# A change to a kernel

A Trainium2 kernel in raw Bass. Each change is traced through the code before it is run; then its result is given, and at the end why.

## The inputs

From the reference program:

~~~python
D_MODEL = 2048
BATCH = 1
SEQ = 512
DEPTH = 1
HEAD_DIM = 64
N_Q_HEADS = 16
N_KV_HEADS = 4
Q_PER_KV = N_Q_HEADS // N_KV_HEADS
ATTN_WIDTH = N_Q_HEADS * HEAD_DIM
KV_WIDTH = N_KV_HEADS * HEAD_DIM
WINDOW = 128
BLOCK = 128
ROPE_THETA = 500000.0
ROT_DIM = HEAD_DIM // 4
CONV_WIDTH = D_MODEL // 2
CONV_K = 3
N_MEM = 256
X_HEADS = 4
X_HEAD_DIM = 128
X_WIDTH = X_HEADS * X_HEAD_DIM
D_FF = -(-8 * D_MODEL // (3 * 256)) * 256
IN_SIZES = (ATTN_WIDTH, KV_WIDTH, KV_WIDTH, CONV_WIDTH, CONV_WIDTH, CONV_WIDTH, D_MODEL, D_MODEL)
IN_WIDTH = sum(IN_SIZES)
EPS = 1e-6
kernel_name = "hybrid_swa_sink_shortconv_gated_merge"
_drawn_inputs = setup_inputs
def setup_inputs(seed: int = 0) -> dict:
    key = jax.random.key(seed)
    ks = jax.random.split(key, 20)
    f32 = jnp.float32
    def nrm(k, shape, scale):
        return jax.random.normal(k, shape, f32) * scale
    L, D = DEPTH, D_MODEL
    return {
        "x": nrm(ks[0], (BATCH, SEQ, D), 1.0),
        "mem": nrm(ks[1], (BATCH, N_MEM, D), 1.0),
        "g_mix": 1.0 + nrm(ks[2], (L, D), 0.02),
        "w_in": nrm(ks[3], (L, D, IN_WIDTH), D ** -0.5),
        "conv_w": nrm(ks[4], (L, CONV_K, CONV_WIDTH), CONV_K ** -0.5),
        "sinks": nrm(ks[5], (L, N_Q_HEADS), 0.5),
        "w_attn_o": nrm(ks[6], (L, ATTN_WIDTH, D), ATTN_WIDTH ** -0.5),
        "w_conv_o": nrm(ks[7], (L, CONV_WIDTH, D), CONV_WIDTH ** -0.5),
        "w_out": nrm(ks[8], (L, D, D), D ** -0.5),
        "g_xattn": 1.0 + nrm(ks[9], (L, D), 0.02),
        "g_mem": 1.0 + nrm(ks[10], (L, D), 0.02),
        "w_xq": nrm(ks[11], (L, D, X_WIDTH), D ** -0.5),
        "w_xkv": nrm(ks[12], (L, D, 2 * X_WIDTH), D ** -0.5),
        "w_xo": nrm(ks[13], (L, X_WIDTH, D), X_WIDTH ** -0.5),
        "g_ffn": 1.0 + nrm(ks[14], (L, D), 0.02),
        "w_gate_up": nrm(ks[15], (L, D, 2 * D_FF), D ** -0.5),
        "w_down": nrm(ks[16], (L, D_FF, D), D_FF ** -0.5),
        "g_final": 1.0 + nrm(ks[17], (D,), 0.02),
    }
def setup_inputs(seed=0):
    import zlib
    import numpy as np
    out = dict(_drawn_inputs(seed))
    spreads = {}
    factors = {'g_mix': 2.914,
     'sinks': 64.0,
     'g_xattn': 8.0,
     'g_mem': 8.0,
     'g_ffn': 14.119,
     'g_final': 7.987}
    for name, (base, spread) in spreads.items():
        noise = np.random.default_rng([zlib.crc32(name.encode()), seed]).standard_normal(out[name].shape)
        drawn = base * np.exp(spread * noise) if base else spread * noise
        out[name] = __import__('jax').numpy.asarray(drawn.astype(out[name].dtype))
    for name, factor in factors.items():
        out[name] = (out[name] * factor).astype(out[name].dtype)
    return out
~~~

## The kernel

This version passes the check below. Parts that the changes do not touch are left out, as marked.

~~~python
from contextlib import ExitStack
import numpy as np
import concourse.bass as bass
from concourse import mybir
F32 = mybir.dt.float32
F32R = mybir.dt.float32r
ACT = mybir.ActivationFunctionType
ALU = mybir.AluOpType
P = 128
D = 2048
SEQ = 512
NMEM = 256
KT = D // P
TT = SEQ // P
MT = NMEM // P
HD = 64
NQ = 16
NKV = 4
PAIRS = NQ // 2
ROT = HD // 4
HALF = ROT // 2
THETA = 500000.0
CONV = D // 2
CT = CONV // P
TAPS = 3
XH = 4
XHD = 128
FF = -(-8 * D // (3 * 256)) * 256
FG = FF // 512
EPS = 1e-6
NEG = -3.0e38
# ... lines 32 to 38 left out
B_QKV = 0
B_CONV = B_QKV + 3 * KT
B_MERGE = B_CONV + 6 * KT
MERGE_BLOCKS = 2 * KT + 2 * CT
B_WOUT = B_MERGE + 4 * MERGE_BLOCKS
B_XQ = B_WOUT + 4 * KT
B_XK = B_XQ + KT
B_XV = B_XK + KT
B_XO = B_XV + KT
B_G0 = B_XO + 4 * XH
B_U0 = B_G0 + KT
B_FFN = B_U0 + KT
FFN_BLOCKS = 3 * KT
B_LAST = B_FFN + (FG - 1) * FFN_BLOCKS
G_QKV = 0
G_CONV = 3
G_MERGE = 9
G_WOUT = G_MERGE + 16
G_XQ = G_WOUT + 4
G_XK = G_XQ + 1
G_XV = G_XK + 1
G_XO = G_XV + 1
G_G0 = G_XO + 4
G_U0 = G_G0 + 1
G_FFN = G_U0 + 1
G_LAST = G_FFN + 6 * (FG - 1)
RAW = 4
SPL = 4
XUNITS = XH * TT
UNITS = PAIRS * TT
def x_units(k):
    first = [(3 * max(b - 1, 0) + 1) // 2 for b in (k, k + 1)]
    return range(min(first[0], XUNITS), min(first[1], XUNITS)) if k >= 1 else range(0)
def rope_table():
    inv = (THETA ** (-np.arange(0, ROT, 2, dtype=np.float32) / np.float32(ROT))).astype(np.float32)
    ang = np.arange(SEQ, dtype=np.float32)[:, None] * inv[None, :]
    return np.concatenate([np.cos(ang), np.sin(ang)], axis=1).astype(np.float32)
def build(nc, x, mem, g_mix, w_in, conv_w, sinks, w_attn_o, w_conv_o, w_out, g_xattn, g_mem,
          w_xq, w_xkv, w_xo, g_ffn, w_gate_up, w_down, g_final, rope, out):
    with ExitStack() as ctx:
        def sem(name):
            return ctx.enter_context(nc.semaphore(name))
        KB = 1024
        base = -(-nc.sbuf_base // 32) * 32
        size = 200 * KB + 7552
        ctx.enter_context(nc.sbuf_tensor("arena", [P, size + base - nc.sbuf_base], mybir.dt.uint8))
        def at(name, off, shape, dt=F32):
            return nc.alloc_sbuf_tensor_at(name, shape, dt, offset=base + off)
# ... lines 87 to 107 left out
        mem_t = at("mem_t", 128 * KB, [P, KT, 2, NMEM], F32R)
        xo_t = at("xo_t", 128 * KB, [P, XH, 2, SEQ], F32R)
        xq_t = at("xq_t", 160 * KB, [P, XH, SEQ])
        kx = at("kx", 168 * KB, [P, XH, NMEM])
        vx = at("vx", 172 * KB, [P, MT, XH * XHD])
        px = at("px", 176 * KB, [P, XUNITS, NMEM])
        act_t = at("act_t", 144 * KB, [P, 4, 2, SEQ], F32R)
# ... lines 115 to 117 left out
        tile4 = at("tile4", 192 * KB, [P, 4, SEQ])
        pt_x = at("pt_x", 96 * KB, [P, XH, MT, SEQ])
        o = 200 * KB
        rbc = at("rbc", o, [P, SEQ]); o += 2 * KB
# ... lines 122 to 143 left out
        bank = [ctx.enter_context(nc.psum_tensor(f"bank{i}", [P, 512], F32)) for i in range(8)]
        A, B = bank[0:4], bank[4:8]
        def banks(g):
            if g < G_MERGE:
                return B if g >= G_CONV or g == 1 else A
            return A if g % 2 else B
# ... lines 150 to 228 left out
            def load(n0, per, i, c, w, row, col):
                n = n0 + c
                free = 2 * (n - RAW) + 2
                if i is None:
                    if n >= RAW:
                        sp.wait_ge(s_lo, free)
                    src = w[row:row + 256, col:col + 512].rearrange("(b p) n -> p b n", p=P)
                    sp.dma_start(raw[:, n % RAW, :, :], src).then_inc(s_raw[n % RAW], 16)
                else:
                    need = sp.to_reg(i * (2 * per) + free)
                    src = w[bass.ds(row, 256), bass.ds(col, 512)].rearrange("(b p) n -> p b n", p=P)
                    sp.dma_start(raw[:, n % RAW, :, :], src).wait_op(s_lo, need, "sem-ge").then_inc(s_raw[n % RAW], 16)
# ... lines 241 to 305 left out
        def _(pe):
            def wait_block(b0, per, i, k):
                pe.wait_ge(s_lo, b0 + k + 1 + (i * per if i is not None else 0))
# ... lines 309 to 322 left out
            def rows(bk, k, n, hi, lo, tiles, inc, wait_bank=None):
                s = k % SPL
                for j in range(tiles):
                    if k == 0 and wait_bank:
                        wait_bank(j)
                    c = slice(j * P, (j + 1) * P)
                    pe.matmul(bk[j][:, :], hi[:, c], w_hi[:, s, :], start=(k == 0), stop=False)
                    pe.matmul(bk[j][:, :], hi[:, c], w_lo[:, s, :], start=False, stop=False)
                    mm = pe.matmul(bk[j][:, :], lo[:, c], w_hi[:, s, :], start=False, stop=(k == n - 1))
                    if k == n - 1:
                        mm.then_inc(s_done, inc)
                if k < n - 1:
                    mm.then_inc(s_used, 1)
            def freed(g, per=0, i=None):
                return lambda j: pe.wait_ge(s_freed, 4 * (g - 2) + j + 1 + (i * per if i is not None else 0))
            def square_sums(bk, n):
                pe.wait_ge(s_sqa, n)
                for t in range(TT):
                    mm = pe.matmul(bk[:, t:t + 1], ssq[:, t * P:(t + 1) * P], ones[:, 0:1], start=True, stop=True)
                mm.then_inc(s_sum, 1)
            def broadcast_rstd(bk, n):
                pe.wait_ge(s_rcol, n)
                for t in range(TT):
                    mm = pe.matmul(bk[:, t * P:(t + 1) * P], rcol[:, t:t + 1].to_broadcast([P, P]), ident[:, :],
                                   start=True, stop=True)
                mm.then_inc(s_rT, 1)
# ... lines 349 to 364 left out
            def qkv_transposes(g, t):
                pe.wait_ge(s_stage, 4 * g + t + 1)
                src = stage[:, t, :, :].rearrange("p h d -> p (h d)") if g < 2 else kdup[:, t, :, :, :].rearrange("p h a d -> p (h a d)")
                for q in range(4):
                    mm = pe.transpose(banks(g)[t][:, q * P:(q + 1) * P], src[:, q * P:(q + 1) * P], ident[:, :])
                mm.then_inc(s_tr, 1)
# ... lines 371 to 385 left out
            def scores(u):
                p, n = divmod(u, TT)
                c0 = 0 if n else P
                pe.wait_ge(s_qkv, 12)
                if u:
                    pe.wait_ge(s_sm, u)
                for e in range(2):
                    r = slice(HD * e, HD * e + HD)
                    mm = pe.matmul((S0, S1)[e][:, c0:256], q_t[r, p, n * P:(n + 1) * P],
                                   k_t[r, p // 2, (n - 1) * P + c0:(n + 1) * P], start=True, stop=True)
                mm.then_inc(s_s, 1)
            def probs_transposes(u):
                n = u % TT
                pe.wait_ge(s_p, u + 1)
                if u:
                    pe.wait_ge(s_pts, u)
                else:
                    pe.wait_ge(s_qkv, 12)
                for c in range(0 if n else 1, 2):
                    for e in range(2):
                        mm = pe.transpose(PT[:, (2 * c + e) * P:(2 * c + e + 1) * P],
                                          probs[:, u % 3, e, c * P:(c + 1) * P], ident[:, :])
                mm.then_inc(s_pT, 1)
            def heads(u):
                p, n = divmod(u, TT)
                pe.wait_ge(s_pts, u + 1)
                if u:
                    pe.wait_ge(s_olo, u)
                for c in range(0 if n else 1, 2):
                    mm = pe.matmul(O[:, 0:256], v_d[:, n - 1 + c, p // 2, :, :].rearrange("p a d -> p (a d)"),
                                   pt_s[:, c, :, :].rearrange("p e q -> p (e q)"), start=(c == 0 or n == 0), stop=(c == 1))
                mm.then_inc(s_o, 1)
            for g in range(6):
                for k in range(KT):
                    wait_block(B_CONV + KT * g, 0, None, k)
                    if g == 0 and k == 0:
                        pe.wait_ge(s_qkv, 8)
                    def wb(j):
                        if g:
                            pe.wait_ge(s_freed, 4 * (G_CONV + g - 1) + j + 1)
                    columns(B, k, KT, h_hi[:, k, :], h_lo[:, k, :], wait_bank=wb)
                    if g == 0 and 6 <= k < 10:
                        qkv_transposes(2, k - 6)
                    slot = KT // 2 * g + k // 2
                    if k % 2 == 0:
                        if 0 <= slot - 11 < UNITS:
                            heads(slot - 11)
                    else:
                        if 0 <= slot - 7 < UNITS:
                            scores(slot - 7)
                        if 0 <= slot - 9 < UNITS:
                            probs_transposes(slot - 9)
            pe.wait_ge(s_olo, UNITS)
            with pe.Fori(0, 4) as i:
                b, g = B_MERGE, G_MERGE
                for kind in range(4):
                    n = KT if kind % 2 == 0 else CT
                    for k in range(n):
                        wait_block(b, MERGE_BLOCKS, i, k)
                        if kind % 2 == 0:
                            hi, lo = h_hi[:, k, :], h_lo[:, k, :]
                        else:
                            if kind == 1:
                                pe.wait_ge(s_clo, k + 1)
                            src = conv_t if kind == 1 else attn_t
                            hi, lo = src[:, k, 0, :], src[:, k, 1, :]
                        columns(banks(g), k, n, hi, lo, wait_bank=freed(g, 16, i))
                    b += n
                    g += 1
            with pe.Fori(0, 2) as i:
                for c in range(2):
                    for k in range(KT):
                        wait_block(B_WOUT + KT * c, 2 * KT, i, k)
                        pe.wait_ge(s_mlo, k + 1)
                        columns(banks(G_WOUT + c), k, KT, mrg_t[:, k, 0, :], mrg_t[:, k, 1, :],
                                wait_bank=freed(G_WOUT + c, 8, i))
            for k in range(KT):
                wait_block(B_XQ, 0, None, k)
                pe.wait_ge(s_hlo, k + 1)
                columns(banks(G_XQ), k, KT, h_hi[:, k, :], h_lo[:, k, :], wait_bank=freed(G_XQ))
                if k == 9:
                    square_sums(B[0], KT)
                if k == 12:
                    broadcast_rstd(B[0], 2)
                if 10 <= k < 14:
                    for m in range(2 * (k - 10), 2 * (k - 10) + 2):
                        kg, t = divmod(m, MT)
                        if m == 0:
                            pe.wait_ge(s_mn, MT)
                        if m >= 3:
                            pe.wait_ge(s_mtlo, m - 2)
                        for q in range(4):
                            mm = pe.transpose(B[1 + m % 3][:, q * P:(q + 1) * P],
                                              mem_n[:, t, (4 * kg + q) * P:(4 * kg + q + 1) * P], ident[:, :])
                        mm.then_inc(s_mT, 1)
            for k in range(KT):
                wait_block(B_XK, 0, None, k)
                if k == 0:
                    pe.wait_ge(s_mtlo, 8)
                    pe.wait_ge(s_rbc, 2)
                columns(banks(G_XK), k, KT, mem_t[:, k, 0, :], mem_t[:, k, 1, :], width=NMEM)
            def x_scores(u):
                h, t = divmod(u, TT)
                if u == 0:
                    pe.wait_ge(s_freed, 4 * G_XK + 4)
                if u >= 4:
                    pe.wait_ge(s_xe, u - 3)
                pe.matmul(B[u % 4][:, 0:NMEM], xq_t[:, h, t * P:(t + 1) * P], kx[:, h, :],
                          start=True, stop=True).then_inc(s_xs, 1)
            def x_transposes(h):
                for c in range(MT):
                    if h:
                        pe.wait_ge(s_xpt, 2 * (h - 1) + c + 1)
                    else:
                        pe.wait_ge(s_freed, 4 * G_XQ + 3 + c)
                    for t in range(TT):
                        pe.wait_ge(s_xp, TT * h + t + 1)
                        mm = pe.transpose(A[2 + c][:, t * P:(t + 1) * P], px[:, TT * h + t, c * P:(c + 1) * P], ident[:, :])
                    mm.then_inc(s_xpT, 1)
            for k in range(KT):
                wait_block(B_XV, 0, None, k)
                rows(banks(G_XV), k, KT, mem_t[:, k, 0, :], mem_t[:, k, 1, :], MT, 2, wait_bank=freed(G_XV))
                for u in x_units(k):
                    x_scores(u)
                for u in x_units(k - 3):
                    if u % TT == TT - 1:
                        x_transposes(u // TT)
            for h in range(XH):
                if h == 0:
                    pe.wait_ge(s_freed, 4 * G_XV + 4)
                pe.wait_ge(s_xpt, 2 * h + 2)
                for c in range(MT):
                    mm = pe.matmul(B[h][:, :], vx[:, c, h * XHD:(h + 1) * XHD], pt_x[:, h, c, :],
                                   start=(c == 0), stop=(c == MT - 1))
                mm.then_inc(s_xoo, 1)
            for c in range(4):
                for k in range(XH):
                    wait_block(B_XO + XH * c, 0, None, k)
                    pe.wait_ge(s_xolo, k + 1)
                    def wb(j):
                        if c == 0:
                            pe.wait_ge(s_xolo, j + 1)
                        if c >= 2:
                            pe.wait_ge(s_freed, 4 * (G_XO + c - 2) + j + 1)
                    columns(banks(G_XO + c), k, XH, xo_t[:, k, 0, :], xo_t[:, k, 1, :], wait_bank=wb)
            def hidden(g, b, per_g, per_b, i, norm=False):
                for k in range(KT):
                    wait_block(b, per_b, i, k)
                    if norm:
                        pe.wait_ge(s_hlo, KT + k + 1)
                    columns(banks(g), k, KT, h_hi[:, k, :], h_lo[:, k, :], wait_bank=freed(g, per_g, i))
                    if norm and k == 12:
                        square_sums(A[0], 2 * KT)
                    if norm and k == 14:
                        broadcast_rstd(A[0], 3)
            def down(g, b, alo, per_g, per_b, i):
                for c in range(4):
                    for k in range(4):
                        wait_block(b + 4 * c, per_b, i, k)
                        if c == 0:
                            pe.wait_ge(s_alo, alo + k + 1 + (i * 4 if i is not None else 0))
                        columns(banks(g + c), k, 4, act_t[:, k, 0, :], act_t[:, k, 1, :], wait_bank=freed(g + c, per_g, i))
            hidden(G_G0, B_G0, 0, 0, None, norm=True)
            pe.wait_ge(s_rbc, 3)
            hidden(G_U0, B_U0, 0, 0, None)
            with pe.Fori(0, FG - 1) as i:
                hidden(G_FFN, B_FFN, 24, FFN_BLOCKS, i)
                down(G_FFN + 1, B_FFN + KT, 0, 24, FFN_BLOCKS, i)
                hidden(G_FFN + 5, B_FFN + 2 * KT, 24, FFN_BLOCKS, i)
            down(G_LAST, B_LAST, 4 * (FG - 1), 0, 0, None)
            FB = banks(G_LAST)
            square_sums(FB[0], 3 * KT)
            for m in range(TT * 4):
                t, kg = divmod(m, 4)
                bk = bank[(m + 1) % 8] if FB is A else bank[(m + 5) % 8]
                if m >= 7:
                    pe.wait_ge(s_y, m - 7 if m > 7 else 1)
                if m == 7:
                    pe.wait_ge(s_rcol, 4)
                if m >= 8:
                    pe.wait_ge(s_y, m - 7)
                for q in range(4):
                    mm = pe.transpose(bk[:, q * P:(q + 1) * P], acc[:, 4 * kg + q, t * P:(t + 1) * P], ident[:, :])
                mm.then_inc(s_fT, 1)
        @block.scalar
        def _(act):
            def hi(b0, g, k, gain=None, per=0, gper=0, i=None):
                n = (b0 + k) // 2
                s = (b0 + k) % SPL
                if k % 2 == 0:
                    act.wait_ge(s_raw[n % RAW], 16 * (n // RAW + 1) + (i * (2 * per) if i is not None else 0))
                if k == SPL - 1 and g:
                    act.wait_ge(s_done, 4 * g + (i * (4 * gper) if i is not None else 0))
                elif b0 + k >= SPL:
                    before = g if k >= SPL else g - 1
                    act.wait_ge(s_used, b0 + k - SPL + 1 - before + (i * (per - gper) if i is not None else 0))
                sc = 1.0 if gain is None else gain[:, k:k + 1]
                nc.scalar.activation(w_hi[:, s, :], raw[:, n % RAW, (b0 + k) % 2, :], ACT.Copy, scale=sc).then_inc(s_hi, 1)
            def group(b0, g, n, gain=None, per=0, gper=0, i=None, after=None):
                for k in range(n):
                    hi(b0, g, k, gain, per, gper, i)
                    if after and n > 4 and 4 <= k < 8:
                        after(k - 4)
                if after and n <= 4:
                    for j in range(4):
                        after(j)
            for m in range(TT * 4):
                t, kg = divmod(m, 4)
                act.wait_ge(s_xT, m + 1)
                nc.scalar.activation(h_hi[:, 4 * kg:4 * kg + 4, t * P:(t + 1) * P],
                                     bank[m % 8][:, :].rearrange("p (k q) -> p k q", k=4), ACT.Copy).then_inc(s_xhi, 1)
                if m == 4:
                    act.wait_ge(s_parT, 1)
                    nc.scalar.activation(par[:, :], bank[7][:, 0:88], ACT.Copy).then_inc(s_par, 1)
                    act.wait_ge(s_par, 1)
            def root(n, dst, var):
                act.wait_ge(s_var, n)
                nc.scalar.activation(dst, var, ACT.Sqrt).then_inc(s_root, 1)
            def q_out(g, t):
                act.wait_ge(s_tr, 4 * g + t + 1)
                dst = q_t[:, 4 * g:4 * g + 4, t * P:(t + 1) * P] if g < 2 else k_t[:, :, t * P:(t + 1) * P]
                nc.scalar.activation(dst, banks(g)[t][:, :].rearrange("p (k q) -> p k q", k=4), ACT.Copy).then_inc(s_qkv, 1)
            for g in range(3):
                for k in range(KT):
                    hi(B_QKV + KT * g, G_QKV + g, k, gmix)
                    if g == 0 and 4 <= k < 8:
                        if k > 4:
                            act.wait_ge(s_ssx, k - 4)
                        nc.scalar.activation(x_sq[:, :], x_nat[:, k - 4, :], ACT.Square,
                                             accum_out=ssx[:, k - 4:k - 3]).then_inc(s_ssx, 1)
# ... lines 616 to 619 left out
            def exps(u):
                r, n = u % 3, u % TT
                s, c0 = st_a[:, u % 4], 0 if n else P
                act.wait_ge(s_sm, u + 1)
                for e in range(2):
                    nc.scalar.activation(probs[:, r, e, c0:256], probs[:, r, e, c0:256], ACT.Exp, bias=s[:, 1, e:e + 1],
                                         accum_out=s[:, 2, e:e + 1])
                nc.scalar.activation(s[:, 3, :], s[:, 4, :], ACT.Exp).then_inc(s_e, 1)
            def probs_out(u):
                act.wait_ge(s_pT, u + 1)
                if u:
                    act.wait_ge(s_o, u)
                c0 = 0 if u % TT else 1
                nc.scalar.activation(pt_s[:, c0:2, :, :].rearrange("p c e q -> p (c e q)"),
                                     PT_[:, 256 * c0:512], ACT.Copy).then_inc(s_pts, 1)
            def heads_hi(u):
                p, n = divmod(u, TT)
                act.wait_ge(s_o, u + 1)
                for e in range(2):
                    r = slice(HD * e, HD * e + HD)
                    last = nc.scalar.activation(attn_t[r, p, 0, n * P:(n + 1) * P], O_[r, e * P:(e + 1) * P], ACT.Copy)
                last.then_inc(s_ohi, 1)
            PT_, O_ = A[2], A[3]
            for g in range(6):
                for k in range(KT):
                    hi(B_CONV + KT * g, G_CONV + g, k, gmix)
                    if g == 0 and 10 <= k < 14:
                        q_out(2, k - 10)
                    if g == 3 and 8 <= k < 12:
                        act.wait_ge(s_freed, 4 * (G_CONV + 2) + k - 7)
                        nc.scalar.activation(conv_t[:, k - 8, 0, :], tile4[:, k - 8, :], ACT.Copy).then_inc(s_chi, 1)
                    if k % 2:
                        slot = KT // 2 * g + k // 2
                        if 0 <= slot - 12 < UNITS:
                            heads_hi(slot - 12)
                        if 0 <= slot - 11 < UNITS:
                            probs_out(slot - 11)
                        if 0 <= slot - 8 < UNITS:
                            exps(slot - 8)
            def conv_hi(j):
                act.wait_ge(s_freed, 4 * (G_CONV + 5) + j + 1)
                nc.scalar.activation(conv_t[:, 4 + j, 0, :], tile4[:, j, :], ACT.Copy).then_inc(s_chi, 1)
            def gate(g, func, gper=0, i=None):
                def f(j):
                    act.wait_ge(s_freed, 4 * g + j + 1 + (i * (4 * gper) if i is not None else 0))
                    nc.scalar.activation(tile4[:, j, :], tile4[:, j, :], func).then_inc(s_gate, 1)
                return f
            def merged_hi(k):
                if k == 0:
                    act.wait_ge(s_done, 4 * (G_MERGE + 13) + 4)
                if k == 8:
                    act.wait_ge(s_done, 4 * (G_MERGE + 15) + 4)
                if k >= 8:
                    act.wait_ge(s_mg, k + 1)
                nc.scalar.activation(mrg_t[:, k, 0, :], acc[:, k, :], ACT.Copy).then_inc(s_mhi, 1)
            M, G, MB = B_MERGE, G_MERGE, MERGE_BLOCKS
            group(M, G, KT, gmix, after=conv_hi)
            with act.Fori(0, 3) as i:
                group(M + KT, G + 1, CT, None, MB, 4, i, gate(G, ACT.Sigmoid, 4, i))
                group(M + KT + CT, G + 2, KT, gmix, MB, 4, i)
                group(M + 2 * KT + CT, G + 3, CT, None, MB, 4, i, gate(G + 2, ACT.Sigmoid, 4, i))
                group(M + MB, G + 4, KT, gmix, MB, 4, i)
            M += 3 * MB
            G += 12
            group(M + KT, G + 1, CT, after=gate(G, ACT.Sigmoid))
            act.wait_ge(s_mg, 8)
            for k in range(KT):
                hi(M + KT + CT, G + 2, k, gmix)
                if k >= 8:
                    merged_hi(k - 8)
            group(M + 2 * KT + CT, G + 3, CT, after=gate(G + 2, ACT.Sigmoid))
            def h_part(t, src):
                act.wait_ge(s_hs, t + 1)
                nc.scalar.activation(h_hi[:, t % KT, :], src, ACT.Copy).then_inc(s_hhi, 1)
            def square(t, src, dst):
                if t % KT >= 4:
                    act.wait_ge(s_sqa, t - 3)
                nc.scalar.activation(dst, src, ACT.Square).then_inc(s_sqr, 1)
            def wout_after(t):
                j = t % 4
                h_part(t, tile4[:, j, :])
                square(t, tile4[:, j, :], acc[:, 12 + j, :])
            for k in range(KT):
                hi(B_WOUT, G_WOUT, k)
                if k >= 6 and k < 14:
                    merged_hi(k + 2)
            for c in range(1, 4):
                for k in range(KT):
                    hi(B_WOUT + KT * c, G_WOUT + c, k)
                    if k in (4, 6, 8, 10):
                        wout_after(4 * (c - 1) + k // 2 - 2)
                    if c == 3 and k in (5, 11):
                        t = k // 11
                        if t:
                            act.wait_ge(s_ssm, t)
                        else:
                            act.wait_ge(s_mem, 16)
                        nc.scalar.activation(mem_sq[:, :], mem_n[:, t, :], ACT.Square, accum_out=ssm[:, t:t + 1]).then_inc(s_ssm, 1)
                    if c == 3 and k == 13:
                        root(2, rmem[:, :], rtm2[:, :])
            def mem_hi(m):
                kg, t = divmod(m, MT)
                act.wait_ge(s_mT, m + 1)
                nc.scalar.activation(mem_t[:, 4 * kg:4 * kg + 4, 0, t * P:(t + 1) * P],
                                     B[1 + m % 3][:, :].rearrange("p (k q) -> p k q", k=4), ACT.Copy).then_inc(s_mthi, 1)
            def rbc_out(bk, n):
                act.wait_ge(s_rT, n)
                nc.scalar.activation(rbc[:, :], bk[:, :], ACT.Copy).then_inc(s_rbc, 1)
            for k in range(KT):
                hi(B_XQ, G_XQ, k, gx)
                if k in (4, 6, 8, 10):
                    wout_after(12 + k // 2 - 2)
                if k == 13:
                    root(3, rcol[:, :], rtm[:, :])
                if k >= 13:
                    mem_hi(2 * (k - 13))
                    mem_hi(2 * (k - 13) + 1)
                if k == 15:
                    rbc_out(B[0], 2)
            for k in range(KT):
                hi(B_XK, G_XK, k, gm)
                if k == 0:
                    mem_hi(6)
                    mem_hi(7)
            def x_exp(u):
                act.wait_ge(s_xm, u + 1)
                nc.scalar.activation(px[:, u, :], B[u % 4][:, 0:NMEM], ACT.Exp, bias=st_x[:, 1, u:u + 1],
                                     scale=XHD ** -0.5, accum_out=st_x[:, 2, u:u + 1]).then_inc(s_xe, 1)
            def probs_after(k):
                for u in x_units(k - 7):
                    if u % TT == TT - 1:
                        h = u // TT
                        for c in range(MT):
                            act.wait_ge(s_xpT, 2 * h + c + 1)
                            nc.scalar.activation(pt_x[:, h, c, :], A[2 + c][:, :], ACT.Copy).then_inc(s_xpt, 1)
            for k in range(KT):
                hi(B_XV, G_XV, k, gm)
                for u in x_units(k - 3):
                    x_exp(u)
                probs_after(k)
            for k in range(XH - 1):
                hi(B_XO, G_XO, k)
                probs_after(KT + k)
            act.wait_ge(s_done, 4 * G_XV + 4)
            nc.scalar.activation(vx[:, 1, :], banks(G_XV)[1][:, :], ACT.Copy).then_inc(s_freed, 2)
            hi(B_XO, G_XO, XH - 1)
            for h in range(XH):
                act.wait_ge(s_xoo, h + 1)
                nc.scalar.activation(xo_t[:, h, 0, :], B[h][:, :], ACT.Copy).then_inc(s_xohi, 1)
            for n in range(4, 16):
                hi(B_XO + n // 4 * 4, G_XO + n // 4, n % 4)
                if n >= 7:
                    h_part(KT + n - 7, acc[:, n - 7, :])
            for k in range(KT):
                hi(B_G0, G_G0, k, gf)
                if k < 7:
                    h_part(KT + 9 + k, acc[:, 9 + k, :])
                if 6 <= k < 14:
                    for t in (2 * (k - 6), 2 * (k - 6) + 1):
                        square(KT + t, acc[:, t, :], tile4[:, t % 4, :])
            def hidden_hi(n0, i=None):
                def f(j):
                    act.wait_ge(s_upp, n0 + j + 1 + (i * 4 if i is not None else 0))
                    nc.scalar.activation(act_t[:, j, 0, :], tile4[:, j, :], ACT.Copy).then_inc(s_ahi, 1)
                return f
            for k in range(KT):
                hi(B_U0, G_U0, k, gf)
                if k == 0:
                    root(4, rcol[:, :], rtm[:, :])
                if k == 2:
                    rbc_out(A[0], 3)
                if 4 <= k < 8:
                    gate(G_G0, ACT.Silu)(k - 4)
            with act.Fori(0, FG - 1) as i:
                b, g, per = B_FFN, G_FFN, FFN_BLOCKS
                group(b, g, KT, gf, per, 6, i, hidden_hi(0, i))
                group(b + KT, g + 1, 4, None, per, 6, i, gate(g, ACT.Silu, 6, i))
                for c in range(1, 4):
                    group(b + KT + 4 * c, g + 1 + c, 4, None, per, 6, i)
                group(b + 2 * KT, g + 5, KT, gf, per, 6, i)
            for k in range(4):
                if k == 3:
                    hidden_hi(4 * (FG - 1))(0)
                hi(B_LAST, G_LAST, k)
            for j in range(1, 4):
                hidden_hi(4 * (FG - 1))(j)
            def f_sq(c):
                def f(j):
                    act.wait_ge(s_freed, 4 * (G_LAST + c) + j + 1)
                    square(2 * KT + 4 * c + j, acc[:, 4 * c + j, :], tile4[:, j, :])
                return f
            for c in range(1, 4):
                group(B_LAST + 4 * c, G_LAST + c, 4, after=f_sq(c - 1))
            for j in range(4):
                f_sq(3)(j)
            root(5, rcol[:, :], rtm[:, :])
        @block.vector
        def _(dve):
            step = [0]
            def link(ins):
                ins.then_inc(s_v, 1)
                step[0] += 1
                dve.wait_ge(s_v, step[0])
            def rsqrt(n, dst, var, tmp, total):
                nc.vector.tensor_scalar(var, total, 1.0 / D, EPS, ALU.mult, ALU.add).then_inc(s_var, 1)
                dve.wait_ge(s_root, n)
                link(nc.vector.reciprocal(dst, dst))
                link(nc.vector.tensor_tensor(tmp, dst, dst, ALU.mult))
                link(nc.vector.tensor_tensor(tmp, tmp, var, ALU.mult))
                link(nc.vector.tensor_scalar(tmp, tmp, -0.5, 1.5, ALU.mult, ALU.add))
                return nc.vector.tensor_tensor(dst, dst, tmp, ALU.mult)
            def lo(b0, per, i, k, g=None):
                n = (b0 + k) // 2
                s = (b0 + k) % SPL
                dve.wait_ge(s_hi, b0 + k + 1 + (i * per if i is not None else 0))
                src = raw[:, n % RAW, (b0 + k) % 2, :]
                if g is None:
                    nc.vector.tensor_tensor(w_lo[:, s, :], src, w_hi[:, s, :], ALU.subtract).then_inc(s_lo, 1)
                else:
                    nc.vector.scalar_tensor_tensor(w_lo[:, s, :], src, g[:, k:k + 1], w_hi[:, s, :],
                                                   ALU.mult, ALU.subtract).then_inc(s_lo, 1)
            def group(b0, n, g=None, per=0, i=None, after=None):
                for k in range(n):
                    lo(b0, per, i, k, g)
                    if after and n > 4 and 3 <= k < 7:
                        after(k - 3)
                if after and n <= 4:
                    for j in range(4):
                        after(j)
            def out_of(g, j, per=0, i=None):
                dve.wait_ge(s_freed, 4 * g + j + 1 + (i * per if i is not None else 0))
            def done(g, j, per=0, i=None):
                dve.wait_ge(s_done, 4 * g + j + 1 + (i * per if i is not None else 0))
            for m in range(TT * 4):
                t, kg = divmod(m, 4)
                dve.wait_ge(s_xhi, m + 1)
                sl = (slice(None), slice(4 * kg, 4 * kg + 4), slice(t * P, (t + 1) * P))
                nc.vector.tensor_tensor(h_lo[sl], bank[m % 8][:, :].rearrange("p (k q) -> p k q", k=4), h_hi[sl],
                                        ALU.subtract).then_inc(s_xlo, 1)
            def rotate(v, nh, t):
                t1, t2 = v[:, :, 0:HALF], v[:, :, HALF:ROT]
                cos = cs[:, t, 0, :].unsqueeze(1).to_broadcast([P, nh, HALF])
                sin = cs[:, t, 1, :].unsqueeze(1).to_broadcast([P, nh, HALF])
                r = rtmp
                nc.vector.tensor_tensor(r[:, 0, 0:nh, :], t1, cos, ALU.mult)
                nc.vector.tensor_tensor(r[:, 1, 0:nh, :], t2, sin, ALU.mult)
                nc.vector.tensor_tensor(r[:, 2, 0:nh, :], t2, cos, ALU.mult)
                link(nc.vector.tensor_tensor(r[:, 3, 0:nh, :], t1, sin, ALU.mult))
                nc.vector.tensor_tensor(t1, r[:, 0, 0:nh, :], r[:, 1, 0:nh, :], ALU.subtract)
                return nc.vector.tensor_tensor(t2, r[:, 2, 0:nh, :], r[:, 3, 0:nh, :], ALU.add)
            def qkv_out(g, t):
                done(g, t)
# ... lines 872 to 910 left out
            def normalised(u):
                s, c0 = st_a[:, u % 4], 0 if u % TT else P
                dve.wait_ge(s_e, u + 1)
                link(nc.vector.tensor_tensor(s[:, 5, :], s[:, 2, :], s[:, 3, :], ALU.add))
                link(nc.vector.reciprocal(s[:, 5, :], s[:, 5, :]))
                for e in range(2):
                    ins = nc.vector.tensor_scalar(probs[:, u % 3, e, c0:256], probs[:, u % 3, e, c0:256], s[:, 5, e:e + 1], None, ALU.mult)
                ins.then_inc(s_p, 1)
            def heads_lo(u):
                p, n = divmod(u, TT)
                dve.wait_ge(s_ohi, u + 1)
                for e in range(2):
                    r = slice(HD * e, HD * e + HD)
                    q = slice(n * P, (n + 1) * P)
                    ins = nc.vector.tensor_tensor(attn_t[r, p, 1, q], A[3][r, e * P:(e + 1) * P], attn_t[r, p, 0, q], ALU.subtract)
                ins.then_inc(s_olo, 1)
            def c_out(g, j):
                done(G_CONV + g, j)
                nc.vector.tensor_tensor(tile4[:, j, :], B[j][:, :], rbc[:, :], ALU.mult).then_inc(s_freed, 1)
            def c_more(g, j):
                dve.wait_ge(s_freed, 4 * (G_CONV + g) + j + 1)
                link(nc.vector.tensor_tensor(tile4[:, j, :], tile4[:, j, :], rbc[:, :], ALU.mult))
            def v_out(g, j):
                done(G_CONV + g, j)
                nc.vector.tensor_tensor(vpad[:, j, 2:2 + SEQ], B[j][:, :], tile4[:, j, :], ALU.mult).then_inc(s_freed, 1)
            def v_more(g, j):
                ct = 4 * (g // 3) + j
                tap = [par[:, 4 * KT + CT * a + ct:4 * KT + CT * a + ct + 1] for a in range(TAPS)]
                dve.wait_ge(s_freed, 4 * (G_CONV + g) + j + 1)
                link(nc.vector.tensor_scalar(tile4[:, j, :], vpad[:, j, 0:SEQ], tap[0], None, ALU.mult))
                link(nc.vector.scalar_tensor_tensor(tile4[:, j, :], vpad[:, j, 1:1 + SEQ], tap[1], tile4[:, j, :], ALU.mult, ALU.add))
                link(nc.vector.scalar_tensor_tensor(tile4[:, j, :], vpad[:, j, 2:2 + SEQ], tap[2], tile4[:, j, :], ALU.mult, ALU.add))
                link(nc.vector.tensor_tensor(tile4[:, j, :], tile4[:, j, :], rbc[:, :], ALU.mult))
            def y_out_(g, j):
                done(G_CONV + g, j)
                nc.vector.tensor_tensor(tile4[:, j, :], B[j][:, :], tile4[:, j, :], ALU.mult).then_inc(s_freed, 1)
            def y_more(g, j):
                ct = 4 * (g // 3) + j
                dve.wait_ge(s_chi, ct + 1)
                nc.vector.tensor_tensor(conv_t[:, ct, 1, :], tile4[:, j, :], conv_t[:, ct, 0, :], ALU.subtract).then_inc(s_clo, 1)
            outs, more = (c_out, v_out, y_out_), (c_more, v_more, y_more)
            def conv_out(g):
                for j in range(4):
                    outs[g % 3](g, j)
# ... lines 955 to 975 left out
            def gate_out(g, per=0, i=None):
                def f(j):
                    done(g, j, per, i)
                    if g == G_G0:
                        dve.wait_ge(s_rbc, 3)
                    nc.vector.tensor_tensor(tile4[:, j, :], banks(g)[j][:, :], rbc[:, :], ALU.mult).then_inc(s_freed, 1)
                return f
            def branch_out(g, first, gates, t, per=0, gper=0, i=None):
                def f(j):
                    done(g, j, per, i)
                    dve.wait_ge(s_gate, gates + j + 1 + (i * gper if i is not None else 0))
                    dst = acc[:, t + j, :] if i is None else acc[:, bass.ds(i * 4 + t + j, 1), :].rearrange("p a n -> p (a n)")
                    nc.vector.tensor_tensor(dst if first else tile4[:, j, :], banks(g)[j][:, :], tile4[:, j, :],
                                            ALU.mult).then_inc(s_freed, 1)
                    if not first:
                        out_of(g, j, per, i)
                        nc.vector.tensor_tensor(dst, dst, tile4[:, j, :], ALU.add).then_inc(s_mg, 1)
                return f
            M, G = B_MERGE, G_MERGE
# ... lines 995 to 1002 left out
                group(b, CT, None, per, i, gate_out(G, 16, i))
                group(b + CT, KT, gmix, per, i, branch_out(G + 1, True, 0, 0, 16, 8, i))
                group(b + CT + KT, CT, None, per, i, gate_out(G + 2, 16, i))
                group(b + 2 * CT + KT, KT, gmix, per, i, branch_out(G + 3, False, 4, 0, 16, 8, i))
            M += 3 * MERGE_BLOCKS
            G += 12
            def merged_lo(k):
                dve.wait_ge(s_mhi, k + 1)
                nc.vector.tensor_tensor(mrg_t[:, k, 1, :], acc[:, k, :], mrg_t[:, k, 0, :], ALU.subtract).then_inc(s_mlo, 1)
            group(M + KT, CT, None, after=gate_out(G))
            for k in range(KT):
                lo(M + KT + CT, 0, None, k, gmix)
                if 3 <= k < 7:
                    branch_out(G + 1, True, 24, 12)(k - 3)
                if k >= 10:
                    merged_lo(k - 10)
            for k in range(6, 8):
                merged_lo(k)
            group(M + 2 * KT + CT, CT, None, after=gate_out(G + 2))
            def h_sum(g, t, dst):
                j = t % 4
                done(g, j)
                nc.vector.tensor_tensor(dst, banks(g)[j][:, :], h_hi[:, t % KT, :], ALU.add).then_inc(s_freed, 1)
                dve.wait_ge(s_freed, 4 * g + j + 1)
                nc.vector.tensor_tensor(dst, dst, h_lo[:, t % KT, :], ALU.add).then_inc(s_hs, 1)
            def h_part(t, src):
                dve.wait_ge(s_hhi, t + 1)
                nc.vector.tensor_tensor(h_lo[:, t % KT, :], src, h_hi[:, t % KT, :], ALU.subtract).then_inc(s_hlo, 1)
            def add_square(t, sq):
                dve.wait_ge(s_sqr, t + 1)
                if t % KT == 0:
                    nc.vector.tensor_copy(ssq[:, :], sq).then_inc(s_sqa, 1)
                else:
                    dve.wait_ge(s_sqa, t)
                    nc.vector.tensor_tensor(ssq[:, :], ssq[:, :], sq, ALU.add).then_inc(s_sqa, 1)
            def wout_after(c, k):
                if k in (5, 7, 9, 11):
                    t = 4 * c + (k - 5) // 2
                    h_part(t, tile4[:, t % 4, :])
                    add_square(t, acc[:, 12 + t % 4, :])
                if k in (3, 5, 7, 9):
                    t = 4 * c + (k - 3) // 2
                    h_sum(G_WOUT + c, t, tile4[:, t % 4, :])
            for k in range(KT):
                lo(B_WOUT, 0, None, k)
                if 3 <= k < 7:
                    branch_out(G + 3, False, 28, 12)(k - 3)
                if k >= 8:
                    merged_lo(k)
            for c in range(1, 4):
                for k in range(KT):
                    lo(B_WOUT + KT * c, 0, None, k)
                    wout_after(c - 1, k)
                    if c == 3 and k == 12:
                        dve.wait_ge(s_ssm, MT)
                        link(rsqrt(2, rmem[:, :], rtm2[:, :], rtp[:, 0:MT], ssm[:, :]))
                    if c == 3 and k >= 14:
                        t = k - 14
                        nc.vector.tensor_scalar(mem_n[:, t, :], mem_n[:, t, :], rmem[:, t:t + 1], None, ALU.mult).then_inc(s_mn, 1)
            def rstd(n, bk):
                dve.wait_ge(s_sum, n)
                rsqrt(n + 2, rcol[:, :], rtm[:, :], rtp[:, :], bk[:, 0:TT]).then_inc(s_rcol, 1)
                dve.wait_ge(s_rcol, n + 1)
            def mem_lo(m):
                kg, t = divmod(m, MT)
                dve.wait_ge(s_mthi, m + 1)
                ks, ts = slice(4 * kg, 4 * kg + 4), slice(t * P, (t + 1) * P)
                nc.vector.tensor_tensor(mem_t[:, ks, 1, ts], B[1 + m % 3][:, :].rearrange("p (k q) -> p k q", k=4),
                                        mem_t[:, ks, 0, ts], ALU.subtract).then_inc(s_mtlo, 1)
            for k in range(KT):
                lo(B_XQ, 0, None, k, gx)
                wout_after(3, k)
                if k == 12:
                    rstd(1, B[0])
                if k >= 13:
                    mem_lo(2 * (k - 13))
                    mem_lo(2 * (k - 13) + 1)
            def xq_out(j):
                done(G_XQ, j)
                if j == 0:
                    dve.wait_ge(s_rbc, 2)
                nc.vector.tensor_tensor(xq_t[:, j, :], banks(G_XQ)[j][:, :], rbc[:, :], ALU.mult).then_inc(s_freed, 1)
            def kx_out(j):
                done(G_XK, j)
                nc.vector.tensor_copy(kx[:, j, :], banks(G_XK)[j][:, 0:NMEM]).then_inc(s_freed, 1)
            def x_max(u):
                dve.wait_ge(s_xs, u + 1)
                link(nc.vector.tensor_reduce(st_x[:, 0, u:u + 1], B[u % 4][:, 0:NMEM], mybir.AxisListType.X, ALU.max))
                nc.vector.tensor_scalar(st_x[:, 1, u:u + 1], st_x[:, 0, u:u + 1], -(XHD ** -0.5), None, ALU.mult).then_inc(s_xm, 1)
            def x_norm(u):
                dve.wait_ge(s_xe, u + 1)
                link(nc.vector.reciprocal(st_x[:, 3, u:u + 1], st_x[:, 2, u:u + 1]))
                nc.vector.tensor_scalar(px[:, u, :], px[:, u, :], st_x[:, 3, u:u + 1], None, ALU.mult).then_inc(s_xp, 1)
            for k in range(KT):
                lo(B_XK, 0, None, k, gm)
                if k == 0:
                    mem_lo(6)
                    mem_lo(7)
                if 3 <= k < 7:
                    xq_out(k - 3)
            for k in range(KT):
                lo(B_XV, 0, None, k, gm)
                if k == 2:
                    for j in range(4):
                        kx_out(j)
                for u in x_units(k - 4):
                    x_norm(u)
                for u in x_units(k - 3):
                    x_max(u)
            for k in range(XH - 1):
                lo(B_XO, 0, None, k)
            done(G_XV, 1)
            nc.vector.tensor_copy(vx[:, 0, :], banks(G_XV)[0][:, :]).then_inc(s_freed, 2)
            lo(B_XO, 0, None, XH - 1)
            for h in range(XH):
                dve.wait_ge(s_xohi, h + 1)
                nc.vector.tensor_tensor(xo_t[:, h, 1, :], B[h][:, :], xo_t[:, h, 0, :], ALU.subtract).then_inc(s_xolo, 1)
            def xo_after(n):
                t = n - 6
                if 0 <= t < KT:
                    h_sum(G_XO + t // 4, KT + t, acc[:, t, :])
                if 1 <= t < KT + 1:
                    h_part(KT + t - 1, acc[:, t - 1, :])
            for n in range(4, 16):
                lo(B_XO + n // 4 * 4, 0, None, n % 4)
                xo_after(n)
            for k in range(KT):
                lo(B_G0, 0, None, k, gf)
                xo_after(16 + k)
                if 7 <= k < 15:
                    for t in (2 * (k - 7), 2 * (k - 7) + 1):
                        add_square(KT + t, tile4[:, t % 4, :])
            rstd(2, A[0])
            def hidden_out(g, gates, n0, per=0, i=None):
                def f(j):
                    done(g, j, per, i)
                    dve.wait_ge(s_gate, gates + j + 1 + (i * 4 if i is not None else 0))
                    nc.vector.tensor_tensor(up[:, j, :], banks(g)[j][:, :], rbc[:, :], ALU.mult).then_inc(s_freed, 1)
                    out_of(g, j, per, i)
                    nc.vector.tensor_tensor(tile4[:, j, :], up[:, j, :], tile4[:, j, :], ALU.mult).then_inc(s_upp, 1)
                    dve.wait_ge(s_ahi, n0 + j + 1 + (i * 4 if i is not None else 0))
                    nc.vector.tensor_tensor(act_t[:, j, 1, :], tile4[:, j, :], act_t[:, j, 0, :], ALU.subtract).then_inc(s_alo, 1)
                return f
            def down_out(g, c, per=0, i=None):
                def f(j):
                    done(g, j, per, i)
                    t = 4 * c + j
                    nc.vector.tensor_tensor(acc[:, t, :], acc[:, t, :], banks(g)[j][:, :], ALU.add).then_inc(s_freed, 1)
                return f
            group(B_U0, KT, gf, after=gate_out(G_G0))
            with dve.Fori(0, FG - 1) as i:
                b, per = B_FFN, FFN_BLOCKS
                group(b, KT, gf, per, i, hidden_out(G_FFN - 1, 32, 0, 24, i))
                group(b + KT, 4, None, per, i, gate_out(G_FFN, 24, i))
                for c in range(1, 4):
                    group(b + KT + 4 * c, 4, None, per, i, down_out(G_FFN + c, c - 1, 24, i))
                group(b + 2 * KT, KT, gf, per, i, down_out(G_FFN + 4, 3, 24, i))
            for k in range(4):
                if k == 3:
                    hidden_out(G_LAST - 1, 32 + 4 * (FG - 1), 4 * (FG - 1))(0)
                lo(B_LAST, 0, None, k)
            for j in range(1, 4):
                hidden_out(G_LAST - 1, 32 + 4 * (FG - 1), 4 * (FG - 1))(j)
            def last_out(g, c):
                def f(j):
                    t = 4 * c + j
                    done(g, j)
                    nc.vector.tensor_tensor(acc[:, t, :], acc[:, t, :], banks(g)[j][:, :], ALU.add).then_inc(s_freed, 1)
                    add_square(2 * KT + t, tile4[:, j, :])
                return f
            for c in range(1, 4):
                group(B_LAST + 4 * c, 4, after=last_out(G_LAST + c - 1, c - 1))
            for j in range(4):
                last_out(G_LAST + 3, 3)(j)
            FB = banks(G_LAST)
            rstd(3, FB[0])
            dve.wait_ge(s_gfin, 16)
            for m in range(TT * 4):
                t, kg = divmod(m, 4)
                bk = bank[(m + 1) % 8] if FB is A else bank[(m + 5) % 8]
                dve.wait_ge(s_fT, m + 1)
                f = slice(512 * kg, 512 * kg + 512)
                nc.vector.scalar_tensor_tensor(y_out[:, t, f], bk[:, :], rcol[:, t:t + 1], gfin[:, f],
                                               ALU.mult, ALU.mult).then_inc(s_y, 1)
_INS = ["x", "mem", "g_mix", "w_in", "conv_w", "sinks", "w_attn_o", "w_conv_o", "w_out", "g_xattn", "g_mem",
        "w_xq", "w_xkv", "w_xo", "g_ffn", "w_gate_up", "w_down", "g_final"]
def kernel(**inputs):
    import concourse.bacc as bacc
    from concourse.bass_utils import run_bass_kernel_spmd
    nc = bacc.Bacc("TRN2", target_bir_lowering=False, num_devices=1)
    arrays, args = {}, []
    for name in _INS:
        a = np.ascontiguousarray(inputs[name])
        arrays[f"in_{name}_dram"] = a
        args.append(nc.dram_tensor(f"in_{name}_dram", a.shape, mybir.dt.from_np(a.dtype), kind="ExternalInput").ap())
    arrays["rope_dram"] = rope_table()
    args.append(nc.dram_tensor("rope_dram", (SEQ, 2 * HALF), F32, kind="ExternalInput").ap())
    args.append(nc.dram_tensor("out_0_dram", (1, SEQ, D), F32, kind="ExternalOutput").ap())
    build(nc, *args)
    r = run_bass_kernel_spmd(nc, [arrays], core_ids=[0])
    return r.results[0]["out_0_dram"]
~~~

## The check

Each version is built for the chip and then run in the instruction-level simulator with its race detector on. The run must end, and the outputs must be finite and agree with the reference within bounds. A version can fail by a data race, a semaphore race, a deadlock, NaN or inf, wrong values, a read of memory that it has not written, or a refusal by the build. The simulator fills memory that was never written with NaN and refuses most reads of bytes that still belong to an earlier tile.

## Change 1, to the kernel above

~~~diff
--- before.py
+++ after.py
@@ -507,7 +507,7 @@
                 rows(banks(G_XV), k, KT, mem_t[:, k, 0, :], mem_t[:, k, 1, :], MT, 2, wait_bank=freed(G_XV))
                 for u in x_units(k):
                     x_scores(u)
-                for u in x_units(k - 3):
+                for u in x_units(k - 4):
                     if u % TT == TT - 1:
                         x_transposes(u // TT)
             for h in range(XH):
@@ -746,7 +746,7 @@
                 nc.scalar.activation(px[:, u, :], B[u % 4][:, 0:NMEM], ACT.Exp, bias=st_x[:, 1, u:u + 1],
                                      scale=XHD ** -0.5, accum_out=st_x[:, 2, u:u + 1]).then_inc(s_xe, 1)
             def probs_after(k):
-                for u in x_units(k - 7):
+                for u in x_units(k - 8):
                     if u % TT == TT - 1:
                         h = u // TT
                         for c in range(MT):
@@ -754,7 +754,7 @@
                             nc.scalar.activation(pt_x[:, h, c, :], A[2 + c][:, :], ACT.Copy).then_inc(s_xpt, 1)
             for k in range(KT):
                 hi(B_XV, G_XV, k, gm)
-                for u in x_units(k - 3):
+                for u in x_units(k - 4):
                     x_exp(u)
                 probs_after(k)
             for k in range(XH - 1):
@@ -763,6 +763,7 @@
             act.wait_ge(s_done, 4 * G_XV + 4)
             nc.scalar.activation(vx[:, 1, :], banks(G_XV)[1][:, :], ACT.Copy).then_inc(s_freed, 2)
             hi(B_XO, G_XO, XH - 1)
+            probs_after(KT + XH - 1)
             for h in range(XH):
                 act.wait_ge(s_xoo, h + 1)
                 nc.scalar.activation(xo_t[:, h, 0, :], B[h][:, :], ACT.Copy).then_inc(s_xohi, 1)
@@ -1105,10 +1106,12 @@
                 if k == 2:
                     for j in range(4):
                         kx_out(j)
-                for u in x_units(k - 4):
-                    x_norm(u)
                 for u in x_units(k - 3):
                     x_max(u)
+                for u in x_units(k - 5):
+                    x_norm(u)
+            for u in x_units(KT - 5):
+                x_norm(u)
             for k in range(XH - 1):
                 lo(B_XO, 0, None, k)
             done(G_XV, 1)
~~~

### Trace

1. The hunks, in order.
 - PE: `x_transposes` moves from `x_units(k - 3)` to `x_units(k - 4)`. It touches A[2], A[3], px, `s_xp`, `s_xpt`, `s_xpT`.
 - Scalar `probs_after`: k-7 becomes k-8 (A[2+c], pt_x, `s_xpt`).
 - Scalar `x_exp`: k-3 becomes k-4 (B[u%4], px, `s_xe`).
 - Scalar: `probs_after(KT + XH - 1)` is added after the last `hi` of XO.
 - Vector: `x_max` now precedes `x_norm`, `x_norm` moves to k-5, and a tail `x_units(KT - 5)` is added.

2. Units by hand. The bounds for b=1..12 are 0,2,3,5,6,8,9,11,12,14,15,17. So units 1={0,1}, 2={2}, 3={3,4}, 4={5}, 5={6,7}, 6={8}, 7={9,10}, 8={11}, 9={12,13}, 10={14}, 11={15}, with nothing from 12 on. Head ends 3, 7, 11, 15 lie in units 3, 5, 8, 11.

3. Is each unit covered once?
 - Scores run at PE k=1..11, x_max at DVE k=4..14, and x_exp at ACT k=5..15.
 - x_norm runs at DVE k=6..15 for units 1..10, and the tail `x_units(11)` covers u=15.
 - Transposes run at PE k=7, 9, 12, 15, the last trip of `range(KT)`.
 - `probs_after` fires at ACT k=11, 13, 16, 19. The XO loop passes 16, 17, 18 and the added call passes 19.
 Every count closes: s_xe 16, s_xp 16, s_xpT 8, s_xpt 8.

4. Can the later exps block the scores? `pe.wait_ge(s_xe, u - 3)` needs exp(u-4).
 - First trip: PE k=3, u=4 needs exp(0) at ACT 5. `hi` at 5 waits for PE block 1, and x_max(0) is at DVE 4. Both are behind PE.
 - Middle: PE k=7, u=10 needs exp(6) at ACT 9. `hi` needs block 5, and x_max(6) at DVE 8 needs a score issued at PE 5.
 - Last: PE k=11, u=15 needs exp(11) at ACT 12. That trip follows `probs_after` at ACT 11, which waits for the PE k=7 transposes, already issued.
 Each dependency reaches backward on PE.

5. Can the transposes block?
 - h=0 at PE 7 needs s_xp>=4: x_norm(3) at DVE 8. Before it, x_max(6,7) needs scores from PE 5, and `lo` at 8 needs `hi` at 8, hence PE block 4. It resolves.
 - h=1 at PE 9 needs s_xpt 1,2 from ACT 11 (`hi` needs block 7; exp(9,10) needs x_max at DVE 10 and scores from PE 7) and x_norm(7) at DVE 10.
 - h=2 at PE 12 needs s_xpt 3,4 from ACT 13 (block 9; exp(12,13) through DVE 12) and x_norm(11) at DVE 13 (block 9).
 - h=3 at PE 15 needs s_xpt 5,6 from ACT 16. `hi(B_XO, G_XO, 0)` there waits for XV block 12 to be used, and PE has issued that. It also needs s_xp>=16 from the tail, which needs exp(15) at ACT 15 and x_max(15) at DVE 14.

6. Does the added Scalar call sit too late? Before it stand `act.wait_ge(s_done, 4 * G_XV + 4)` and the k=3 `hi`, which waits `s_done` for the same total. `rows` at k=15 raises s_done by 2 per tile, twice, and is issued before the h=3 transposes, so neither wait needs s_xpt 7,8. The call then waits s_xpT 7,8 from PE k=15. DVE needs only that same `hi` for `lo` of XO block 3, and its `s_xohi` wait follows later on ACT. PE waits `s_xpt, 2 * h + 2` per head, so h=3 takes the late copies after heads 0..2. No cycle forms.

7. Is a PSUM bank or SBUF range reused early?
 - B[u%4] is rewritten after `s_xe` u-3. Exp(u-4) itself waited for x_max(u-4) through `s_xm`, so both readers are finished.
 - A[2+c] is rewritten after s_xpt for the preceding head.
 - G_XV=31 is odd, so its rows hold A[0] and A[1]. The vx copies there touch other banks than the A[2], A[3] transposes.
 - B[h] for the head products follows PE's s_xp>=16, so exps 12..15 are finished.
 - XO c=1 writes bank set A with no freed wait in `wb`. A[2] and A[3] were last read by `probs_after` for h=3, covered by PE's earlier wait s_xpt>=8. A[0] and A[1] are covered by `s_freed, 4 * G_XV + 4`.

8. Does the Vector reordering disturb px or st_x? x_max(u) and x_norm(v) use distinct columns. x_norm waits `s_xe, u + 1`, so the exp's px and accumulator output have landed, and `link` orders the reciprocal before its scalar use. This matters because the Trainium skill's Vector page says a same-engine read-after-write needs a semaphore. The tail call keeps the same link.

9. Aliases: pt_x spans 96 to 112 KiB and its neighbours' declarations are partly left out. The next printed write that might overlap is `h_sum` into acc, which waits `done(G_XO, 0)`. The Trainium skill's TensorE page says matmuls complete in program order, so every pt_x read is finished. xo_t lies over mem_t, and its first write waits `s_xoo`, issued after the last `rows`. The operands themselves are unchanged, so legality is not in play.

10. Weighing: no fault was found. The riskiest access is the h=3 copy of A[2+c] into pt_x, now after XO's last `hi`. It is closed by `pe.wait_ge(s_xpt, 2 * h + 2)` for its reader and the bank's next writer. The shift is uniform and both tails are drained, so the forecast is a pass.

Verdict before the run: it passes the check (chance of passing: 95 in 100).

### Result

The version passed the check.

## Why change 1 passed

A near version deadlocked:

~~~text
DeadlockException: Deadlock detected!
simulate(): machine quiescent with 25 timeline(s) still parked — deadlock:
  core 0 I-11691: parked on SemWait { wait: SyncWait { sync_type: semaphore, id: 164, ant_name: Some("xheads_hi_ready"), wait_mode: sem_ge_imm, wait_value: Some(1), wait_reg: None }, receive_overhead_ns: 7 }
  core 0 I-5378: parked on SemWait { wait: SyncWait { sync_type: semaphore, id: 160, ant_name: Some("xprobs_ready"), wait_mode: sem_ge_imm, wait_value: Some(16), wait_reg: None }, receive_overhead_ns: 29 }
[cut]
~~~

From that version to this one:

~~~diff
--- before.py
+++ after.py
@@ -1111,4 +1111,6 @@
                 for u in x_units(k - 5):
                     x_norm(u)
+            for u in x_units(KT - 5):
+                x_norm(u)
             for k in range(XH - 1):
                 lo(B_XO, 0, None, k)
~~~

The shift could most easily have broken at the last softmax unit. `x_units(11)` is {15}. With `x_norm` at `x_units(k - 5)` inside `range(KT)`, the last trip is k=15 and reaches only `x_units(10)` = {14}. So `s_xp` would stop at 15.

The head 3 transposes on the PE wait `s_xp, TT * h + t + 1`, which is 16 for t=3. The added tail `for u in x_units(KT - 5): x_norm(u)` supplies that sixteenth increment.

It stands before the Vector engine's XO work. Its own input, exp(15), comes at Scalar k=15 and needs nothing from the waiting transposes.

The near version lacks only this tail. Its message shows I-5378 parked on `xprobs_ready` for 16, likely this PE wait. I-11691 is parked on `xheads_hi_ready` for 1, likely the Vector wait `s_xohi, h + 1`: the Scalar copies that raise it need head products, which stand behind the stuck transposes.

The Scalar side has a like tail: `probs_after(KT + XH - 1)` handles `x_units(11)`, since the XO loop stops at KT+2. No run without that call is shown.

The rule comes from the code: each wait needs its full count of increments, issued before any instruction that depends on that wait. The message agrees with it for this one wait.

On a chip. No chip run of this version is shown, and a pass in the simulator leaves that open.

The trace in hindsight. The forecast was right. Steps 3 and 5 decided it: step 3 counts the tail as covering u=15, and step 5 shows that head 3 needs `s_xp>=16` from it. Step 6 settles the matching Scalar tail.

One description is wrong: steps 1 and 10 call `hi(B_XO, G_XO, XH - 1)` the last `hi` of XO, but it is the last of XO's first group only, and twelve more follow in `for n in range(4, 16)`. The conclusion does not rest on it.

Step 7 does not mention the first use of A[2] and A[3]. That is held by `s_freed, 4 * G_XQ + 3 + c`. Step 9 rests partly on left-out declarations, since the place of `acc` is not printed, so its overlap with pt_x was a guess.

The pass settles those doubts for the simulator only. The near run confirms that the Vector tail is needed.

To carry over. When a software-pipelined stage is moved one trip later in a fixed loop, list the units that its last trip reaches, and check that a drain after the loop issues the rest before anything that waits on their count.
